# A change to a kernel

A Trainium2 kernel in raw Bass. Each change is traced through the code before it is run; then its result is given, and at the end why.

## The inputs

From the reference program:

~~~python
D_MODEL = 1024
BATCH = 1
SEQ = 256
DEPTH = 2
DEC_BATCH = 8
DEC_SEQ = 8
PAST_LEN = 2048
PAGE_SIZE = 128
D_MIX = D_MODEL
D_SSD = D_MIX // 2
SSD_HEAD_DIM = 64
N_SSD_HEADS = D_SSD // SSD_HEAD_DIM
N_SSD_GROUPS = 2
SSD_HEADS_PER_GROUP = N_SSD_HEADS // N_SSD_GROUPS
D_STATE = 128
CONV_W = 4
CONV_DIM = D_SSD + 2 * N_SSD_GROUPS * D_STATE
D_ATTN = D_MIX - D_SSD
HEAD_DIM = 64
N_Q_HEADS = D_ATTN // HEAD_DIM
N_KV_HEADS = 2
Q_PER_KV = N_Q_HEADS // N_KV_HEADS
KV_DIM = N_KV_HEADS * HEAD_DIM
WINDOW = 128
BLOCK = 128
ROPE_THETA = 10000.0
N_META = 16
META_PAD = (-N_META) % BLOCK
IN_DIM = D_SSD + CONV_DIM + N_SSD_HEADS + D_ATTN + 2 * KV_DIM
D_FF = 2816
N_EXPERTS = 8
TOP_K = 2
MOE_BLOCK = 128
N_DENSE = (DEPTH + 1) // 2
N_MOE = DEPTH // 2
EPS = 1e-6
NEG = -1e30
ATTN_SCALE = HEAD_DIM ** -0.5
kernel_name = 'hymba_ssd_swa_sink_moe_step'
~~~

The reference program's inputs, by name, type and shape:

~~~text
x_prompt: float32 [1, 256, 1024]
x_sample: float32 [8, 8, 1024]
state_ssm: float32 [2, 8, 8, 64, 128]
state_conv: float32 [2, 8, 3, 1024]
cache_meta_k: float32 [2, 8, 16, 2, 64]
cache_meta_v: float32 [2, 8, 16, 2, 64]
cache_win_k: float32 [2, 8, 128, 2, 64]
cache_win_v: float32 [2, 8, 128, 2, 64]
meta_tokens: float32 [16, 1024]
norm_mix_w: float32 [2, 1024]
w_in: float32 [2, 1024, 2312]
conv_w: float32 [2, 4, 1024]
conv_b: float32 [2, 1024]
dt_bias: float32 [2, 8]
a_log: float32 [2, 8]
d_skip: float32 [2, 8]
ssd_norm_w: float32 [2, 512]
q_norm_w: float32 [2, 64]
k_norm_w: float32 [2, 64]
sinks: float32 [2, 8]
attn_norm_w: float32 [2, 512]
w_out: float32 [2, 1024, 1024]
norm_ffn_w: float32 [2, 1024]
w_gate: float32 [1, 1024, 2816]
w_up: float32 [1, 1024, 2816]
w_down: float32 [1, 2816, 1024]
w_router: float32 [1, 1024, 8]
moe_w_gate: float32 [1, 8, 1024, 2816]
moe_w_up: float32 [1, 8, 1024, 2816]
moe_w_down: float32 [1, 8, 2816, 1024]
~~~

## The kernel

This version passes the check below. Parts that the changes do not touch are left out, as marked.

~~~python
from contextlib import ExitStack
import numpy as np
import concourse.bass as bass
from concourse import mybir
F32 = mybir.dt.float32
U32 = mybir.dt.uint32
I32 = mybir.dt.int32
ALU = mybir.AluOpType
ACT = mybir.ActivationFunctionType
AX = mybir.AxisListType
D = 1024
DK = D // 128
LAYERS = 2
META, SEQ = 16, 256
NP = META + SEQ
SB, ST = 8, 8
NT = NP + SB * ST
TILES = ((0, 128), (128, 128), (256, NT - 256))
# ... lines 19 to 21 left out
NCONV = NPAD - 3
S0 = NP + 3
WIN = 128
# ... lines 25 to 33 stand in the diff
RING, SLAB = 11, 2048
GU_SLABS = FC
DOWN_SLABS = FC // 2
FFN_SLABS = GU_SLABS + DOWN_SLABS
IN_SLABS, OUT_SLABS = 10, 4
FOLDED = (0, 6, 3, 6)
# ... lines 40 to 51 left out
def constants():
# ... lines 53 to 57 left out
    def rows(a):
        return np.pad(a, ((0, 128 - a.shape[0]), (0, 0)))
    parts = {"ident": np.eye(128, dtype=np.float32)}
# ... lines 61 to 84 left out
    last = np.concatenate([(j <= i) & (i - j < WIN), np.ones((128, META), bool)], 1)
    parts["mask_c"] = mask(last | (r % 32 >= NP - 256))
    tq, bq = r % ST, r // 32
    w, m, n = np.arange(WIN)[None, :], np.arange(4 * META)[None, :], np.arange(NT - 256)[None, :] - (NP - 256)
    new = [(n >= 0) & (n // ST == bq + 4 * half) & (n % ST <= tq) for half in range(2)]
    parts["mask_s"] = mask(np.concatenate([new[0], np.broadcast_to(w > tq, (128, WIN)), m // META == bq, new[1]], 1))
# ... lines 91 to 96 stand in the diff
        n += a.shape[1]
    return np.ascontiguousarray(np.concatenate(list(parts.values()), 1), dtype=np.float32), at
CONST, CONST_AT = constants()
def bc(ap, axis, n):
    a = ap.unsqueeze(axis)
    shape = list(a.shape)
    shape[axis] = n
    return a.to_broadcast(shape)
GROUP = 4
# ... lines 106 to 111 left out
def weight_loads(a, l):
# ... lines 113 to 116 left out
    rows = w.rearrange("(k p) n -> p k n", p=128)
# ... lines 118 to 120 left out
    for part in range(2):
# ... lines 122 to 147 left out
def hymba_step(nc, a, o):
# ... lines 149 to 158 left out
    with scope:
        def sb(name, cols, dt=F32, rows=128):
            return scope.enter_context(nc.sbuf_tensor(name, [rows, cols], dt))
        def sem(name):
            return scope.enter_context(nc.semaphore(name))
        bank = [scope.enter_context(nc.psum_tensor(f"bank{i}", [128, 512], F32)) for i in range(8)]
# ... lines 165 to 168 left out
        params = sb("params", 128)
        small = sb("small", 512)
        arena_cols = 20736
        arena = sb("arena", arena_cols)
        index8 = sb("index8", 24, U32)
        row_of = sb("row_of", 6, I32)
        more_of = sb("more_of", 6, I32)
# ... lines 176 to 182 stand in the diff
            at, n = CONST_AT[name]
            return const[:, at:at + n]
        ident, halves, turn, cosT, sinT, iota = (C(x) for x in ("ident", "halves", "turn", "cos", "sin", "iota"))
        upper, lower = C("upper"), C("lower")
# ... lines 187 to 260 left out
        squares = [arena[:, at9:at9 + DK * NT].rearrange("p (k t) -> p k t", k=DK) for at9 in (9 * NT + DK * RAWC + DK * NPAD, 9 * NT + DK * RAWC)]
        squares = [squares[0], squares[1], squares[0], squares[0]]
        hidT = arena[:, 0:FC * NT].rearrange("p (f t) -> p f t", f=FC)
        gate_s = [arena[:, FC * NT + i * NT:FC * NT + (i + 1) * NT] for i in range(2)]
# ... lines 265 to 273 stand in the diff
        last_pick = arena[:, 11300:11300 + 3 * SLOTS].rearrange("p (i s) -> p i s", i=3)
        last_rows = arena[0:SLOTS, 8608:8608 + NT]
# ... lines 276 to 284 stand in the diff
            return route[:, i:i + n].rearrange("p (i e) -> p i e", e=w)
        sm = [0]
# ... lines 287 to 310 left out
        ones = sb("ones", 128)
# ... lines 312 to 346 left out
        gu_psum, silu_ready, hid_ready, down_psum = sem("gu_psum"), sem("silu_ready"), sem("hid_ready"), sem("down_psum")
        logit_psum, chosen, gates_exp, count_psum, placed = (sem(x) for x in ("logit_psum", "chosen", "gates_exp", "count_psum", "placed"))
        router_ready, raw_psum, raw_kept, xtok_act = (sem(x) for x in ("router_ready", "raw_psum", "raw_kept", "xtok_act"))
        xg_psum, xg_ready = sem("xg_psum"), sem("xg_ready")
        rows_blank, rows_scattered, xrows_here = (sem(x) for x in ("rows_blank", "rows_scattered", "xrows_here"))
        yT_psum, yT_ready, y_psum, ytok_ready, ytok_free, y_stored = (sem(x) for x in ("yT_psum", "yT_ready", "y_psum", "ytok_ready", "ytok_free", "y_stored"))
        y_here = [sem(f"y_here{i}") for i in range(3)]
        xtok_psum, summed, tokens_stored = (sem(x) for x in ("xtok_psum", "summed", "tokens_stored"))
        last_picked, last_psum, last_ready, last_added = (sem(x) for x in ("last_picked", "last_psum", "last_ready", "last_added"))
# ... lines 356 to 365 left out
        def _(sp):
            xp, xs, mt = a["x_prompt"][0], a["x_sample"].rearrange("b t d -> (b t) d"), a["meta_tokens"]
            sp.dma_start(xtok_in[0:META, 0, :], mt).then_inc(tokens_here, 16)
            sp.dma_start(xtok_in[META:128, 0, :], xp[0:112, :]).then_inc(tokens_here, 16)
            sp.dma_start(xtok_in[:, 1, :], xp[112:240, :]).then_inc(tokens_here, 16)
            sp.dma_start(xtok_in[0:16, 2, :], xp[240:256, :]).then_inc(tokens_here, 16)
            sp.dma_start(xtok_in[16:80, 2, :], xs).then_inc(tokens_here, 16)
            for n, loads in enumerate(fixed):
                if n == 4:
                    sp.dma_start(const[:, 128:], a["const"][:, 128:]).then_inc(const_here, 16)
                if n >= RING:
# ... lines 377 to 390 stand in the diff
                        which, k0, nk, c0, cols = gu_slab(j)
                        w = (a["moe_w_gate"], a["moe_w_up"])[which]
                        dst = slots[s].rearrange("p (k n) -> p k n", k=nk)
                        src = w[0, e, 128 * k0:128 * (k0 + nk), c0:c0 + cols].rearrange("(k p) n -> p k n", p=128)
                    else:
                        r0 = 256 * (j - GU_SLABS)
# ... lines 397 to 407 stand in the diff
                sp.dma_start(yp[0:112, :], x_tok[META:128, 0, :]).then_inc(tokens_stored, 16)
                sp.wait_ge(summed, done + 2)
                sp.dma_start(yp[112:240, :], x_tok[:, 1, :]).then_inc(tokens_stored, 16)
                sp.wait_ge(summed, done + 3)
                sp.dma_start(yp[240:256, :], x_tok[0:16, 2, :]).then_inc(tokens_stored, 16)
# ... lines 413 to 423 stand in the diff
        def _(pool):
            pool.memset(ones[:, :], 1.0).then_inc(set_up, 1)
# ... lines 426 to 428 left out
            with nc.allow_non_contiguous_dma(reason="small tables"):
                def fold_squares(n):
                    sq = squares[n]
                    for k in range(1, FOLDED[n] + 1):
# ... lines 433 to 435 left out
                        nc.gpsimd.tensor_tensor(sq[:, 0, :], sq[:, 0, :], sq[:, k, :], ALU.add).then_inc(squares_added, 1)
# ... lines 437 to 459 left out
                for l in range(LAYERS):
                    if l:
                        pool.wait_ge(hid_ready, 1)
# ... lines 463 to 487 left out
                    for name, t in (("k", ktok), ("v", vtok)):
                        def rows(ap):
                            return ap.rearrange("w g d -> w (g d)")
                        pool.dma_start(rows(o[f"p_meta_{name}"][l, 0]), t[0:META, 0, :]).then_inc(outputs_stored, 16)
                        pool.dma_start(rows(o[f"p_win_{name}"][l, 0, 0:112]), t[16:128, 1, :]).then_inc(outputs_stored, 16)
                        pool.dma_start(rows(o[f"p_win_{name}"][l, 0, 112:128]), t[0:16, 2, :]).then_inc(outputs_stored, 16)
                        for b in range(SB):
                            pool.dma_start(rows(o[f"s_win_{name}"][l, b, WIN - ST:WIN]), t[16 + 8 * b:24 + 8 * b, 2, :]).then_inc(outputs_stored, 16)
                    def load_states(pr):
                        pool.dma_start(h0[pr], a["state_ssm"][l, :, 2 * pr:2 * pr + 2].rearrange("b h p n -> (h p) b n")).then_inc(h0_here[pr], 16)
                    def batch_blocks(g):
                        nc.gpsimd.tensor_tensor(Bexp[0:80, :, :], bc(Btok[0:80, 2, 128 * g:128 * g + 128], 1, SB), bc(C("batch")[0:80, :], 2, 128), ALU.mult).then_inc(Bexp_ready, 1)
# ... lines 500 to 509 left out
                    if l:
# ... lines 511 to 515 left out
                        nc.gpsimd.tensor_tensor(router[:, :, 0:EXPERTS], wdt, bc(params[:, r0:r0 + DK], 2, EXPERTS), ALU.mult).then_inc(router_ready, 1)
                    pool.wait_ge(tok_ready, 5 * l + 2)
                    batch_blocks(0)
                    for pr in range(4):
# ... lines 520 to 524 left out
                            batch_blocks(1)
                        pool.wait_ge(sstate_ready, 2 * (n + 1))
# ... lines 527 to 533 stand in the diff
                        if i or c:
# ... lines 535 to 543 stand in the diff
                    for i, (t0, n) in enumerate(TILES):
                        for c in range(2):
                            if paced:
                                pool.wait_ge(gu_psum, 2 * FC + 2 * GROUPS * (EXPERTS - 1) + 7 + 2 * i + c)
# ... lines 548 to 563 stand in the diff
            pool.wait_ge(outputs_stored, 16 * LAYERS * (2 + 2 * (3 + SB)))
            pool.wait_ge(kv_stored, 32 * LAYERS)
# ... lines 566 to 568 left out
        def _(pe):
# ... lines 570 to 576 left out
            def half_rows(i, half):
                t0, n = TILES[i]
                where = bank[((2, 5, 4), (6, 1, 2))[half][i]]
# ... lines 580 to 582 left out
            def norm_sums(n):
                first = FOLDED[n]
# ... lines 585 to 603 left out
            for l in range(LAYERS):
# ... lines 605 to 867 left out
                def token_rows(out, chunks, i):
                    t0, n = TILES[i]
# ... lines 870 to 1052 left out
                if l == 0:
# ... lines 1054 to 1071 left out
                    for half in range(2):
                        for f in range(FC):
# ... lines 1074 to 1077 left out
                            pe.wait_ge(hid_ready, f + 1)
                            for i in range(4):
                                if half and f == 0:
                                    pe.wait_ge(xT_ready, 16 + i + 1)
                                if blk == 0 and i == 3:
                                    pe.wait_ge(hid_ready, FC - 1)
# ... lines 1084 to 1091 left out
            pe.wait_ge(chosen, 1)
            m = R(0)
            for j in range(3):
                nj = TILES[j][1]
                for i in range(j, 3):
                    n = TILES[i][1]
                    after = lower[0:n, LOFF[1] + 128:LOFF[1] + 128 + nj] if i == j else ones[0:n, 0:nj]
                    ins = mm(bank[7][0:nj, 32 + 8 * j:40 + 8 * j], after, m[0:n, i, :], start=(i == j), stop=(i == 2))
            ins.then_inc(count_psum, 1)
            pe.wait_ge(rstd_ready, 4)
            for i, (t0, n) in enumerate(TILES):
# ... lines 1103 to 1108 stand in the diff
            pe.wait_ge(placed, 1)
# ... lines 1110 to 1132 stand in the diff
                        pe.wait_ge(hid_ready, k * GROUPS + (FC + g - 1))
                    elif g == 1 and not first:
                        pe.wait_ge(ytok_ready, 2 * k)
                    for w in range(2):
                        into = bank[((3, 4), (2, 7))[g % 2][w]]
                        held = [4 * g + 2 * w, 4 * g + 2 * w + 1] if nf == GROUP else [WIDE + w]
                        for j in held:
                            which, k0, nk, c0, cols = gu_slab(j)
                            s = (MOE0 + j) % RING
                            pe.wait_ge(slab_here[s], k * (16 * FFN_SLABS // RING) + (fixed_seen[s] + 16 * (j // RING + 1)))
                            weights = slots[s].rearrange("p (k n) -> p k n", k=nk)
# ... lines 1144 to 1151 stand in the diff
                            owed[0] += 1
                        ins.then_inc(gu_psum, 1)
# ... lines 1154 to 1160 stand in the diff
                    s = (MOE0 + j) % RING
                    if f % 2 == 0:
                        pe.wait_ge(slab_here[s], k * (16 * FFN_SLABS // RING) + (fixed_seen[s] + 16 * (j // RING + 1)))
                    if f % GROUP == 0:
                        pe.wait_ge(hid_ready, k * GROUPS + (FC + f // GROUP + 1))
# ... lines 1166 to 1173 stand in the diff
                        elif c < DK - 1:
                            pay(ins)
# ... lines 1176 to 1206 stand in the diff
            def link(ins):
                step[0] += 1
                ins.then_inc(act_step, 1)
                act.wait_ge(act_step, step[0])
# ... lines 1211 to 1215 left out
            with nc.allow_non_contiguous_dma(reason="small tables"):
                act.dma_start(ident, a["const"][:, 0:128]).then_inc(ident_here, 16)
                prow = conv_[:, 128:256]
                for l in range(LAYERS):
                    r = PARAM_ROWS * l
                    def row(r0, n, src):
# ... lines 1222 to 1230 left out
            def half_rows(i, half):
                act.wait_ge(xtok_psum, 3 * half + i + 1)
                n = TILES[i][1]
                f(x_tok[0:n, i, 512 * half:512 * half + 512], bank[((2, 5, 4), (6, 1, 2))[half][i]][0:n, :], ACT.Copy).then_inc(xtok_act, 1)
            def norm(n, out):
# ... lines 1236 to 1242 left out
                f(out, out, ACT.Exp, scale=-0.5).then_inc(rstd_ready, 1)
            for l in range(LAYERS):
# ... lines 1245 to 1376 left out
                def decays(pr):
                    if pr >= 2:
                        act.wait_ge(ypair_psum, 4 * l + pr - 1)
                    for hh in range(2):
                        h = 2 * pr + hh
                        R, E = decay_rows[:, NT * hh:NT * hh + NT], decay[h % 4]
# ... lines 1383 to 1391 left out
                def states_turned(pr):
# ... lines 1393 to 1395 left out
                    f(h0T[pr % 2][:, 0:4, :], bank[2][:, :].rearrange("p (b n) -> p b n", b=4), ACT.Copy).then_inc(h0T_act, 1)
                def group_norm(g):
# ... lines 1398 to 1403 left out
                    f(rstd_m, rstd_m, ACT.Exp, scale=-0.5).then_inc(mixrstd_ready, 1)
# ... lines 1405 to 1411 left out
                f(rstd_m[:, 0:80], rstd_m[:, 0:80], ACT.Exp, scale=-0.5).then_inc(mixrstd_ready, 1)
# ... lines 1413 to 1425 left out
                if l == 0:
                    silu_table()
                    for c in range(FC):
                        act.wait_ge(gu_psum, 2 * c + 1)
                        if c >= 2:
                            act.wait_ge(hid_ready, c - 1)
                        f(gate_s[c % 2], bank[1 + c % 2][:, 0:NT], ACT.Silu).then_inc(silu_ready, 1)
            for i, half in ((1, 0), (2, 0), (0, 1), (1, 1), (2, 1)):
# ... lines 1434 to 1470 stand in the diff
            step = [0]
            def link(ins):
                step[0] += 1
                ins.then_inc(dve_step, 1)
                dve.wait_ge(dve_step, step[0])
# ... lines 1476 to 1487 left out
            for l in range(LAYERS):
# ... lines 1489 to 1797 left out
                if l == 0:
# ... lines 1799 to 1802 left out
                    for c in range(FC):
                        dve.wait_ge(silu_ready, c + 1)
                        dve.wait_ge(gu_psum, 2 * c + 2)
                        v.tensor_tensor(hidT[:, c, :], gate_s[c % 2], bank[3 + c % 2][:, 0:NT], ALU.mult).then_inc(hid_ready, 1)
                    for i in range(DK):
                        dve.wait_ge(down_psum, i + 1)
                        v.tensor_tensor(xT[:, i, :], xT[:, i, :], bank[(5, 6, 7, 1)[i % 4]][:, 0:NT], ALU.add).then_inc(xT_ready, 1)
# ... lines 1810 to 1824 left out
            lg, top, oh1, oh2, gate, mm_ = R(24), R(48), R(104), R(128), R(152), R(0)
# ... lines 1826 to 1832 left out
            v.tensor_scalar(which[:, 0, :], idx[:, 0, 0:2], nowhere, None, ALU.add)
            link(v.tensor_copy(which[:, 1:3, :], idx[:, 1:3, 0:2]))
            iota8 = bc(iota[:, 0:8], 1, 3)
            v.tensor_tensor(oh1, iota8, which[:, :, 0:1].to_broadcast([128, 3, 8]), ALU.is_equal)
            link(v.tensor_tensor(oh2, iota8, which[:, :, 1:2].to_broadcast([128, 3, 8]), ALU.is_equal))
# ... lines 1838 to 1845 stand in the diff
            dve.wait_ge(count_psum, 2)
# ... lines 1847 to 1861 stand in the diff
            sel = route[:, 300:348].rearrange("p (i c e) -> p i c e", i=3, c=2)
            v.tensor_tensor(sel[:, :, 0, :], row, oh1, ALU.mult)
            link(v.tensor_tensor(sel[:, :, 1, :], row, oh2, ALU.mult))
            link(v.tensor_reduce(route[:, 384:390], route[:, 300:348].rearrange("p (i e) -> p i e", e=8), AX.X, ALU.add))
            link(v.tensor_tensor(route[:, 384:386], route[:, 384:386], aside, ALU.add))
            v.tensor_copy(row_of[:, :], route[:, 384:390]).then_inc(placed, 1)
            dve.wait_ge(router_here, 32)
            dve.wait_ge(xtok_act, 6)
            for i, (t0, n) in enumerate(TILES):
                v.scalar_tensor_tensor(out=hn_tok[0:n, i, :], in0=x_tok[0:n, i, :], scalar=rstd_t[0:n, i:i + 1], in1=w_row[0:n, :], op0=ALU.mult, op1=ALU.mult).then_inc(hn_ready, 1)
            dve.wait_ge(gates_exp, 1)
# ... lines 1873 to 1884 stand in the diff
                if c == 0:
# ... lines 1886 to 1916 stand in the diff
                    cols = slice(512 * half, 512 * half + 512)
                    ins = v.tensor_tensor(x_tok[0:n, i, cols], x_tok[0:n, i, cols], bank[(3, 4, 5, 6, 2, 7)[2 * i + half]][0:n, :], ALU.add)
                    if half == 0:
# ... lines 1920 to 1934 stand in the diff
                dve.wait_ge(tokens_stored, 16 * 4)
                for i in range(3):
# ... lines 1937 to 1954 left out
    arrays, ins, outs = {}, {}, {}
# ... lines 1956 to 1958 left out
        ins[name] = nc.dram_tensor(f"in_{name}", x.shape, F32, kind="ExternalInput").ap()
# ... lines 1960 to 1966 left out
~~~

## The check

Each version is built for the chip and then run in the instruction-level simulator with its race detector on. The run must end, and the outputs must be finite and agree with the reference within bounds. A version can fail by a data race, a semaphore race, a deadlock, NaN or inf, wrong values, a read of memory that it has not written, or a refusal by the build. The simulator fills memory that was never written with NaN and refuses most reads of bytes that still belong to an earlier tile.

## Change 1, to the kernel above

~~~diff
--- before.py
+++ after.py
@@ -25,9 +25,13 @@
 FF = 2816
 FC = FF // 128
 EXPERTS = 8
-SLOTS = 108
+SLOTS = 112
 ROUTED = NT - META
-PASSES = -(-ROUTED // SLOTS)
+PASSES = 3
+ROWS_OF_RANK = (108, 112, 100, 96, 90, 86, 82, 78)
+RANK_AT = (0, 7, 1, 6, 2, 5, 4, 3)
+ROWS_AT = tuple(ROWS_OF_RANK[r] for r in RANK_AT)
+FIRST_KEY = 4096.0
 EPS = 1e-6
 NEG = -1e30
 PAST = 2048
@@ -91,6 +95,13 @@
     parts["batch"] = rows(np.concatenate([np.zeros((NP - 256, SB)), np.kron(np.eye(SB), np.ones((ST, 1)))]).astype(np.float32))
     parts["iota"] = np.tile(np.arange(128, dtype=np.float32), (128, 1))
     parts["expert"] = (np.arange(128)[:, None] % 32 == np.arange(EXPERTS)[None, :]).astype(np.float32)
+    rank = np.zeros((128, 24), np.float32)
+    rank[:, 0:8] = -np.arange(8)
+    rank[:, 0] = FIRST_KEY
+    rank[:, 8:16] = ROWS_OF_RANK
+    rank[:, 16:24] = 8 * rank[:, 8:16]
+    rank[:, 16] += FIRST_KEY
+    parts["rank"] = rank
     at, n = {}, 0
     for name, a in parts.items():
         at[name] = (n, a.shape[1])
@@ -176,7 +187,8 @@
         head_sums_kept = nc.dram_tensor("head_sums_kept", [LAYERS, HEADS, NT], F32, kind="Internal").ap()
         xg_rows = nc.dram_tensor("xg_rows", [(PASSES * EXPERTS + 1) * SLOTS, D], F32, kind="Internal").ap()
         y_rows = nc.dram_tensor("y_rows", [(PASSES * EXPERTS + 1) * SLOTS, D], F32, kind="Internal").ap()
-        crowded = sb("crowded", 1, I32)
+        crowded = sb("crowded", 1 + EXPERTS, I32)
+        order_of = sb("order_of", EXPERTS, U32)
         router_ = sb("router", 32 * DK)
         router = router_[:, :].rearrange("p (k n) -> p k n", k=DK)
         def C(name):
@@ -265,9 +277,8 @@
         rstd_f = rstd_m
         hn_tok = arena[:, 0:3072].rearrange("p (i n) -> p i n", i=3)
         x_tok = arena[:, 3072:6144].rearrange("p (i n) -> p i n", i=3)
-        hid = arena[:, 6144:6144 + FC * SLOTS].rearrange("p (f s) -> p f s", f=FC)
+        hid_ = arena[:, 6144:6144 + FC * SLOTS]
         xg_ = arena[:, 8944:8944 + DK * SLOTS]
-        xg = xg_.rearrange("p (k s) -> p k s", k=DK)
         ytok = arena[0:SLOTS, 9840:9840 + D]
         yT = arena[:, 10864:10864 + DK * SLOTS]
         pick = arena[:, 10864:10864 + 3 * SLOTS].rearrange("p (i s) -> p i s", i=3)
@@ -276,9 +287,10 @@
         xrows = arena[0:SLOTS, 13300:13300 + D]
         blank = arena[0:SLOTS, 10440:10440 + D]
         ysum = arena[:, 14400:14400 + 6 * D].rearrange("p (i c n) -> p i c n", i=3, c=2)
-        gsil = [arena[:, 11760 + GROUP * SLOTS * i:11760 + GROUP * SLOTS * (i + 1)].rearrange("p (f s) -> p f s", f=GROUP) for i in range(2)]
+        gsil = [arena[:, 11760 + GROUP * SLOTS * i:11760 + GROUP * SLOTS * (i + 1)] for i in range(2)]
         route = arena[:, 12700:13100]
         w_row = arena[:, 14400:14400 + D]
+        ranks = arena[:, 13120:13248]
         logitsT = arena[:, 13300:13300 + NT]
         rstd_t = arena[:, 13110:13113]
         def R(i, n=24, w=8):
@@ -377,14 +389,14 @@
                     sp.wait_ge(slab_free, n - RING + 1)
                 for rows, view, src in loads:
                     sp.dma_start(view(slab(n)[rows, :]), src).then_inc(slab_here[n % RING], 16)
-            def expert_rows(k):
+            def expert_rows(k, where):
                 sp.wait_ge(rows_scattered, 16 * 3 * 2)
                 sp.wait_ge(xg_psum, 2 * k + 4)
-                sp.dma_start(xrows, xg_rows[SLOTS:, :].rearrange("(k s) d -> k s d", s=SLOTS)[k]).then_inc(xrows_here, 16)
-            def expert_slabs(k, e, rows=True):
+                sp.dma_start(xrows, xg_rows.rearrange("(k s) d -> k s d", s=SLOTS)[where]).then_inc(xrows_here, 16)
+            def expert_slabs(k, e, rows_at):
                 for j in range(FFN_SLABS):
-                    if j == 18 and rows:
-                        expert_rows(k)
+                    if j == 18 and rows_at is not None:
+                        expert_rows(k, rows_at)
                     s = (MOE0 + j) % RING
                     sp.wait_ge(slab_free, k * FFN_SLABS + (MOE0 + j - RING + 1))
                     if j < GU_SLABS:
@@ -397,11 +409,14 @@
                         dst = slots[s].rearrange("p (r n) -> p r n", r=2)
                         src = a["moe_w_down"][0, e, r0:r0 + 256, :].rearrange("(r p) n -> p r n", p=128)
                     sp.dma_start(dst, src).then_inc(slab_here[s], 16)
-            with sp.Fori(0, EXPERTS - 1) as e:
-                expert_slabs(e, e)
-            expert_slabs(EXPERTS - 1, EXPERTS - 1, rows=False)
-            sp.wait_ge(placed, 2)
-            fullest = sp.value_load(crowded[0:1, 0:1], min_val=0, max_val=NT)
+            for k in range(EXPERTS):
+                if k:
+                    sp.wait_ge(placed, 3)
+                    e = sp.value_load(crowded[0:1, 1 + RANK_AT[k]:2 + RANK_AT[k]], min_val=0, max_val=EXPERTS - 1)
+                else:
+                    e = 0
+                expert_slabs(k, e, RANK_AT[k + 1] if k < EXPERTS - 1 else None)
+            fullest = sp.value_load(crowded[0:1, 0:1], min_val=0, max_val=8 * NT)
             yp, ys = o["y_prompt"][0], o["y_sample"].rearrange("b t d -> (b t) d")
             def outputs(done):
                 sp.wait_ge(summed, done + 1)
@@ -413,11 +428,11 @@
                 sp.dma_start(ys, x_tok[16:80, 2, :]).then_inc(tokens_stored, 16)
             outputs(0)
             sp.wait_ge(tokens_stored, 16 * 4)
-            with sp.If(fullest > SLOTS):
-                expert_rows(EXPERTS - 1)
+            with sp.If(fullest > 0):
+                expert_rows(EXPERTS - 1, EXPERTS)
                 with sp.Fori(1, PASSES) as b:
                     with sp.Fori(0, EXPERTS) as e:
-                        expert_slabs(b * EXPERTS + e, e)
+                        expert_slabs(b * EXPERTS + e, e, b * EXPERTS + e + 1)
                 outputs(3)
                 sp.wait_ge(tokens_stored, 16 * 8)
         @block.gpsimd
@@ -527,7 +542,7 @@
                         pool.dma_start(o["s_ssm"][l, :, 2 * pr:2 * pr + 2].rearrange("b h p n -> (h p) b n"), h0[pr]).then_inc(states_stored[n % 2], 16)
                     fold_squares(2 * l + 1)
                 pool.dma_start(w_row, a["norm_ffn_w"][1].partition_broadcast(128)).then_inc(router_here, 16)
-                pool.wait_ge(placed, 3)
+                pool.wait_ge(placed, 4)
                 pool.wait_ge(hn_ready, 27)
                 for i, (t0, n) in enumerate(TILES):
                     for c in range(2):
@@ -535,9 +550,9 @@
                             pool.wait_ge(gu_psum, 2 * FC + 2 * i + c)
                         pool.indirect_dma_start(out=xg_rows, out_offset=bass.IndirectOffsetOnAxis(ap=row_of[0:n, 2 * i + c:2 * i + c + 1], axis=0),
                                                 in_=hn_tok[0:n, i, :], in_offset=None).then_inc(rows_scattered, 16)
-                def expert_rows(k, stored):
+                def expert_rows(k, where, stored):
                     pool.wait_ge(ytok_ready, 2 * k + 2)
-                    pool.dma_start(y_rows.rearrange("(k s) d -> k s d", s=SLOTS)[k], ytok).then_inc(y_stored, 16)
+                    pool.dma_start(y_rows.rearrange("(k s) d -> k s d", s=SLOTS)[where], ytok).then_inc(y_stored, 16)
                     pool.wait_ge(y_stored, 16 * stored + 16)
                     pool.sem_inc(ytok_free, 1)
                 def rows_back(rows, paced=False):
@@ -548,16 +563,16 @@
                             pool.indirect_dma_start(out=ysum[0:n, i, c, :], out_offset=None, in_=y_rows,
                                                     in_offset=bass.IndirectOffsetOnAxis(ap=rows[0:n, 2 * i + c:2 * i + c + 1], axis=0)).then_inc(y_here[i], 16)
                 pool.sem_inc(ytok_free, 1)
-                with pool.Fori(0, EXPERTS - 1) as e:
-                    expert_rows(e, e)
+                for k in range(EXPERTS - 1):
+                    expert_rows(k, RANK_AT[k], k)
                 rows_back(row_of, paced=True)
                 pool.sem_inc(ytok_free, 1)
-                fullest = pool.value_load(crowded[0:1, 0:1], min_val=0, max_val=NT)
-                with pool.If(fullest > SLOTS):
+                fullest = pool.value_load(crowded[0:1, 0:1], min_val=0, max_val=8 * NT)
+                with pool.If(fullest > 0):
                     with pool.Fori(1, PASSES) as b:
                         with pool.Fori(0, EXPERTS) as e:
-                            expert_rows(b * EXPERTS + e, b * EXPERTS + e - 1)
-                    pool.wait_ge(placed, 4)
+                            expert_rows(b * EXPERTS + e, b * EXPERTS + e, b * EXPERTS + e - 1)
+                    pool.wait_ge(placed, 5)
                     rows_back(more_of)
                     for i in range(3):
                         pool.wait_ge(y_here[i], 64)
@@ -1103,6 +1118,10 @@
                 ins = mm(bank[0][0:n, 400 + i:401 + i], rstd_f[0:1, t0:t0 + n], ones[0:1, 0:1], start=True, stop=True)
             ins.then_inc(count_psum, 1)
             half_rows(0, 1)
+            for i in range(3):
+                n = TILES[i][1]
+                ins = mm(bank[3][:, 0:8], ones[0:n, :], m[0:n, i, :], start=(i == 0), stop=(i == 2))
+            ins.then_inc(count_psum, 1)
             half_rows(1, 1)
             pe.wait_ge(xtok_act, 1)
             half_rows(2, 1)
@@ -1110,23 +1129,27 @@
             for c in range(DK):
                 if c % 4 == 0:
                     pe.wait_ge(xtok_act, 3 + 3 * (c // 4))
+                if c == 6:
+                    pe.wait_ge(placed, 2)
                 for i, (t0, n) in enumerate(TILES):
-                    ins = mm(bank[(0, 5, 4, 3)[c // 2]][:, SLOTS * (c % 2):SLOTS * (c % 2) + SLOTS], x_tok[0:n, i, 128 * c:128 * c + 128], pick[0:n, i, :], start=(i == 0), stop=(i == 2))
+                    ins = mm(bank[(0, 5, 4, 3)[c // 2]][:, ROWS_AT[0] * (c % 2):ROWS_AT[0] * (c % 2) + ROWS_AT[0]], x_tok[0:n, i, 128 * c:128 * c + 128], pick[0:n, i, 0:ROWS_AT[0]], start=(i == 0), stop=(i == 2))
                     if i < 2:
                         pay(ins)
                 if c % 2:
                     ins.then_inc(xg_psum, 1)
             pe.wait_ge(placed, 2)
-            def turn_rows(k):
+            def turn_rows(k, rows):
                 pe.wait_ge(xrows_here, 16 * k + 16)
                 for c in range(DK):
-                    ins = nc.tensor.transpose(bank[c // 4][:, SLOTS * (c % 4):SLOTS * (c % 4) + SLOTS], xrows[:, 128 * c:128 * c + 128], ident[0:SLOTS, 0:SLOTS])
+                    ins = nc.tensor.transpose(bank[c // 4][:, rows * (c % 4):rows * (c % 4) + rows], xrows[0:rows, 128 * c:128 * c + 128], ident[0:rows, 0:rows])
                     if c % 4 == 3:
                         ins.then_inc(xg_psum, 1)
                     else:
                         pay(ins)
-            def expert_pass(k, first=False, last=False):
+            def expert_pass(k, rows, rows_next, first=False):
                 pe.wait_ge(xg_ready, 2 * k + 2)
+                xg = xg_[:, 0:DK * rows].rearrange("p (k s) -> p k s", k=DK)
+                hid = hid_[:, 0:FC * rows].rearrange("p (f s) -> p f s", f=FC)
                 for g in range(GROUPS):
                     nf = min(GROUP, FC - GROUP * g)
                     if g >= 2:
@@ -1144,8 +1167,8 @@
                             for fi in range(nf):
                                 for c in range(nk):
                                     for half in range(2):
-                                        rows, col = slice(64 * half, 64 * half + 64), 128 * fi + 64 * half
-                                        ins = mm(into[rows, SLOTS * fi:SLOTS * fi + SLOTS], weights[:, c, col:col + 64], xg[:, k0 + c, :],
+                                        part, col = slice(64 * half, 64 * half + 64), 128 * fi + 64 * half
+                                        ins = mm(into[part, rows * fi:rows * fi + rows], weights[:, c, col:col + 64], xg[:, k0 + c, :],
                                                  start=(k0 + c == 0 and fi == 0), stop=(k0 + c == DK - 1), skip_group_check=True)
                                     if fi < nf - 1 or c < nk - 1:
                                         pay(ins)
@@ -1154,7 +1177,7 @@
                 if first:
                     pe.wait_ge(last_picked, 1)
                     for i, (t0, n) in enumerate(TILES):
-                        ins = nc.tensor.transpose(bank[0][0:SLOTS, t0:t0 + n], last_pick[0:n, i, :], ident[0:n, 0:n])
+                        ins = nc.tensor.transpose(bank[0][0:ROWS_AT[-1], t0:t0 + n], last_pick[0:n, i, 0:ROWS_AT[-1]], ident[0:n, 0:n])
                     ins.then_inc(last_psum, 1)
                 for f in range(FC):
                     j = GU_SLABS + f // 2
@@ -1166,8 +1189,8 @@
                     weights = slots[s].rearrange("p (r n) -> p r n", r=2)[:, f % 2, :]
                     for c in range(DK):
                         for half in range(2):
-                            rows, col = slice(64 * half, 64 * half + 64), 128 * c + 64 * half
-                            ins = mm(bank[5 + c // 4][rows, SLOTS * (c % 4):SLOTS * (c % 4) + SLOTS], weights[:, col:col + 64], hid[:, f, :],
+                            part, col = slice(64 * half, 64 * half + 64), 128 * c + 64 * half
+                            ins = mm(bank[5 + c // 4][part, rows * (c % 4):rows * (c % 4) + rows], weights[:, col:col + 64], hid[:, f, :],
                                      start=(f == 0 and c % 4 == 0), stop=(f == FC - 1), skip_group_check=True)
                         if f == FC - 1 and c % 4 == 3:
                             ins.then_inc(yT_psum, 1)
@@ -1176,31 +1199,32 @@
                     owed[0] += f % 2
                 if first:
                     pe.wait_ge(last_ready, 1)
-                if not last:
-                    turn_rows(k)
+                if rows_next:
+                    turn_rows(k, rows_next)
                 pe.wait_ge(ytok_free, k + 1)
                 pe.wait_ge(yT_ready, 2 * k + 2)
                 for c in range(DK):
-                    ins = nc.tensor.transpose(bank[(2, 7)[c // 4]][0:SLOTS, 128 * (c % 4):128 * (c % 4) + 128], yT[:, SLOTS * c:SLOTS * c + SLOTS], ident)
+                    ins = nc.tensor.transpose(bank[(2, 7)[c // 4]][0:rows, 128 * (c % 4):128 * (c % 4) + 128], yT[:, rows * c:rows * c + rows], ident)
                     if c % 4 == 3:
                         ins.then_inc(y_psum, 1)
                     else:
                         pay(ins)
                 assert owed[0] == 0
-            fullest = pe.value_load(crowded[0:1, 0:1], min_val=0, max_val=NT)
-            for e in range(EXPERTS):
-                expert_pass(e, e == 0, e == EXPERTS - 1)
+            for k in range(EXPERTS):
+                expert_pass(k, ROWS_AT[k], ROWS_AT[k + 1] if k < EXPERTS - 1 else 0, first=(k == 0))
             pe.wait_ge(ytok_ready, 2 * EXPERTS)
             for i, (t0, n) in enumerate(TILES):
                 for half in range(2):
-                    mm(bank[(3, 4, 5, 6, 2, 7)[2 * i + half]][0:n, :], last_rows[:, t0:t0 + n], ytok[:, 512 * half:512 * half + 512], start=True, stop=True).then_inc(last_psum, 1)
-            with pe.If(fullest > SLOTS):
+                    mm(bank[(3, 4, 5, 6, 2, 7)[2 * i + half]][0:n, :], last_rows[0:ROWS_AT[-1], t0:t0 + n], ytok[0:ROWS_AT[-1], 512 * half:512 * half + 512], start=True, stop=True).then_inc(last_psum, 1)
+            pe.wait_ge(placed, 3)
+            fullest = pe.value_load(crowded[0:1, 0:1], min_val=0, max_val=8 * NT)
+            with pe.If(fullest > 0):
                 pe.wait_ge(last_added, 3)
                 pe.wait_ge(summed, 3)
-                turn_rows(EXPERTS - 1)
+                turn_rows(EXPERTS - 1, SLOTS)
                 with pe.Fori(1, PASSES) as b:
                     with pe.Fori(0, EXPERTS) as e:
-                        expert_pass(b * EXPERTS + e)
+                        expert_pass(b * EXPERTS + e, SLOTS, SLOTS)
         @block.scalar
         def _(act):
             step = [0]
@@ -1434,37 +1458,36 @@
                 half_rows(i, half)
             act.wait_ge(chosen, 2)
             f(R(96, 3, 1)[:, :, 0], R(96, 3, 1)[:, :, 0], ACT.Exp).then_inc(gates_exp, 1)
-            def rows_turned(k):
+            def rows_turned(k, rows):
                 act.wait_ge(xg_psum, 2 * k + 5)
-                f(xg_[:, 0:4 * SLOTS], bank[0][:, 0:4 * SLOTS], ACT.Copy).then_inc(xg_ready, 1)
-            def expert_pass(k, last=False):
+                f(xg_[:, 0:4 * rows], bank[0][:, 0:4 * rows], ACT.Copy).then_inc(xg_ready, 1)
+            def expert_pass(k, rows, rows_next):
                 for g in range(GROUPS):
                     nf = min(GROUP, FC - GROUP * g)
                     act.wait_ge(gu_psum, 2 * k * GROUPS + (2 * FC + 2 * g + 1))
                     act.wait_ge(hid_ready, k * GROUPS + (FC + g - 1))
-                    f(gsil[g % 2][:, 0:nf, :], bank[(3, 2)[g % 2]][:, 0:nf * SLOTS].rearrange("p (f s) -> p f s", f=nf), ACT.Silu).then_inc(silu_ready, 1)
+                    f(gsil[g % 2][:, 0:nf * rows], bank[(3, 2)[g % 2]][:, 0:nf * rows], ACT.Silu).then_inc(silu_ready, 1)
                 act.wait_ge(yT_psum, 2 * k + 1)
-                f(yT[:, 0:4 * SLOTS], bank[5][:, 0:4 * SLOTS], ACT.Copy).then_inc(yT_ready, 1)
-                if not last:
-                    rows_turned(k)
+                f(yT[:, 0:4 * rows], bank[5][:, 0:4 * rows], ACT.Copy).then_inc(yT_ready, 1)
+                if rows_next:
+                    rows_turned(k, rows_next)
                 act.wait_ge(y_psum, 2 * k + 1)
-                f(ytok[:, 0:512], bank[2][0:SLOTS, :], ACT.Copy).then_inc(ytok_ready, 1)
+                f(ytok[0:rows, 0:512], bank[2][0:rows, :], ACT.Copy).then_inc(ytok_ready, 1)
             silu_table()
             for c in range(DK):
                 act.wait_ge(xg_psum, c // 2 + 1)
                 p = PARAM_ROWS + R_FFN + c
-                ins = f(xg[:, c, :], bank[(0, 5, 4, 3)[c // 2]][:, SLOTS * (c % 2):SLOTS * (c % 2) + SLOTS], ACT.Identity, scale=params[:, p:p + 1])
+                ins = f(xg_[:, ROWS_AT[0] * c:ROWS_AT[0] * c + ROWS_AT[0]], bank[(0, 5, 4, 3)[c // 2]][:, ROWS_AT[0] * (c % 2):ROWS_AT[0] * (c % 2) + ROWS_AT[0]], ACT.Identity, scale=params[:, p:p + 1])
             ins.then_inc(xg_ready, 2)
-            act.wait_ge(placed, 2)
-            with act.Fori(0, EXPERTS - 1) as e:
-                expert_pass(e)
-            expert_pass(EXPERTS - 1, last=True)
-            fullest = act.value_load(crowded[0:1, 0:1], min_val=0, max_val=NT)
-            with act.If(fullest > SLOTS):
-                rows_turned(EXPERTS - 1)
+            for k in range(EXPERTS):
+                expert_pass(k, ROWS_AT[k], ROWS_AT[k + 1] if k < EXPERTS - 1 else 0)
+            act.wait_ge(placed, 3)
+            fullest = act.value_load(crowded[0:1, 0:1], min_val=0, max_val=8 * NT)
+            with act.If(fullest > 0):
+                rows_turned(EXPERTS - 1, SLOTS)
                 with act.Fori(1, PASSES) as b:
                     with act.Fori(0, EXPERTS) as e:
-                        expert_pass(b * EXPERTS + e)
+                        expert_pass(b * EXPERTS + e, SLOTS, SLOTS)
         @block.vector
         def _(dve):
             v = nc.vector
@@ -1838,8 +1861,10 @@
             v.tensor_tensor(mm_, oh1, oh2, ALU.add).then_inc(chosen, 1)
             ex, g1, g2 = R(96, 3, 1), R(100, 3, 1), R(88, 3, 1)
             link(v.tensor_tensor(ex, top[:, :, 1:2], top[:, :, 0:1], ALU.subtract))
-            base, row, over, slot0 = R(200), R(224), R(248), R(176)
-            link(v.tensor_scalar(base, iota8, float(SLOTS), None, ALU.mult))
+            row, over, slot0 = R(224), R(248), R(176)
+            total, key, sorted_key, rank, room, moved, is_last, base = (ranks[:, 8 * i:8 * i + 8] for i in range(8))
+            above, at_rank = (x.rearrange("p (e r) -> p e r", e=8) for x in (ranks[:, 64:128], route[:, 300:364]))
+            tie, rows_of_rank, fullest_key = (C("rank")[:, 8 * i:8 * i + 8] for i in range(3))
             dve.wait_ge(count_psum, 1)
             v.scalar_tensor_tensor(out=gate[:, 0:2, :], in0=bank[7][:, 32:48].rearrange("p (i e) -> p i e", i=2), scalar=1.0, in1=mm_[:, 0:2, :], op0=ALU.add, op1=ALU.mult)
             link(v.scalar_tensor_tensor(out=gate[0:80, 2, :], in0=bank[7][0:80, 48:56], scalar=1.0, in1=mm_[0:80, 2, :], op0=ALU.add, op1=ALU.mult))
@@ -1847,15 +1872,37 @@
             v.tensor_copy(rstd_t[:, 0:2], bank[0][:, 400:402])
             link(v.tensor_copy(rstd_t[0:80, 2:3], bank[0][0:80, 402:403]))
             for i, (t0, n) in enumerate(TILES):
-                ins = v.tensor_scalar(pick[0:n, i, :], iota[0:n, 1:SLOTS + 1], gate[0:n, i, 0:1], rstd_t[0:n, i:i + 1], ALU.is_equal, ALU.mult)
+                ins = v.tensor_scalar(pick[0:n, i, 0:ROWS_AT[0]], iota[0:n, 1:ROWS_AT[0] + 1], gate[0:n, i, 0:1], rstd_t[0:n, i:i + 1], ALU.is_equal, ALU.mult)
             ins.then_inc(placed, 1)
             v.tensor_copy(slot0[:, 0:2, :], bank[7][:, 32:48].rearrange("p (i e) -> p i e", i=2))
-            link(v.tensor_copy(slot0[0:80, 2, :], bank[7][0:80, 48:56]))
-            link(v.tensor_tensor(route[0:1, 350:358], slot0[0:1, 0, :], mm_[0:1, 0, :], ALU.add))
-            link(v.tensor_reduce(route[0:1, 380:381], route[0:1, 350:358], AX.X, ALU.max))
+            v.tensor_copy(slot0[0:80, 2, :], bank[7][0:80, 48:56])
+            dve.wait_ge(count_psum, 3)
+            link(v.tensor_copy(total, bank[3][:, 0:8]))
+            v.tensor_tensor(ex, ex, rstd_t.unsqueeze(2), ALU.mult).then_inc(chosen, 1)
+            link(v.scalar_tensor_tensor(out=key, in0=total, scalar=8.0, in1=tie, op0=ALU.mult, op1=ALU.add))
+            v.tensor_tensor(above, bc(key, 1, 8), bc(key, 2, 8), ALU.is_gt).then_inc(placed, 1)
+            link(v.max(sorted_key, key))
+            link(v.max_index(order_of[:, :], sorted_key, key))
+            v.tensor_copy(crowded[0:1, 1:1 + EXPERTS], order_of[0:1, :])
+            link(v.tensor_tensor(sorted_key[0:1, :], sorted_key[0:1, :], fullest_key[0:1, :], ALU.subtract))
+            link(v.tensor_reduce(route[0:1, 380:381], sorted_key[0:1, :], AX.X, ALU.max))
+            link(v.tensor_scalar(route[0:1, 380:381], route[0:1, 380:381], 0.0, None, ALU.max))
             v.tensor_copy(crowded[0:1, 0:1], route[0:1, 380:381]).then_inc(placed, 1)
-            v.tensor_tensor(ex, ex, rstd_t.unsqueeze(2), ALU.mult).then_inc(chosen, 1)
-            link(v.tensor_tensor(row, slot0, base, ALU.add))
+            link(v.tensor_reduce(rank, above, AX.X, ALU.add))
+            link(v.tensor_tensor(at_rank, bc(iota[:, 0:8], 1, 8), bc(rank, 2, 8), ALU.is_equal))
+            link(v.tensor_tensor(at_rank, at_rank, bc(rows_of_rank, 1, 8), ALU.mult))
+            link(v.tensor_reduce(room, at_rank, AX.X, ALU.add))
+            link(v.tensor_tensor(over, slot0, bc(room, 1, 3), ALU.is_ge))
+            v.tensor_scalar(room, room, -1.0, float(SLOTS), ALU.mult, ALU.add)
+            v.tensor_scalar(is_last, rank, float(RANK_AT[-1]), None, ALU.is_equal)
+            link(v.tensor_tensor(moved, iota[:, 0:8], rank, ALU.subtract))
+            v.tensor_scalar(base, rank, float(SLOTS), None, ALU.mult)
+            link(v.scalar_tensor_tensor(out=moved, in0=moved, scalar=float(SLOTS), in1=room, op0=ALU.mult, op1=ALU.add))
+            link(v.tensor_tensor(row, slot0, bc(base, 1, 3), ALU.add))
+            v.tensor_tensor(lg, over, bc(moved, 1, 3), ALU.mult)
+            link(v.tensor_tensor(over, over, bc(room, 1, 3), ALU.mult))
+            v.tensor_tensor(row, row, lg, ALU.add)
+            link(v.tensor_tensor(slot0, slot0, over, ALU.add))
             for b in range(1, PASSES):
                 link(v.tensor_scalar(over, slot0, float(SLOTS * b), float(SLOTS * (EXPERTS - 1)), ALU.is_ge, ALU.mult))
                 link(v.tensor_tensor(row, row, over, ALU.add))
@@ -1873,12 +1920,16 @@
             link(v.tensor_scalar(g1, ex, 1.0, None, ALU.add))
             link(v.reciprocal(g1, g1))
             link(v.tensor_tensor(g2, ex, g1, ALU.mult))
-            g_last = [route[:, 350 + 3 * i:353 + 3 * i] for i in range(3)]
-            v.tensor_tensor(g_last[0], oh1[:, :, EXPERTS - 1], g1[:, :, 0], ALU.mult)
-            link(v.tensor_tensor(g_last[1], oh2[:, :, EXPERTS - 1], g2[:, :, 0], ALU.mult))
-            link(v.tensor_tensor(g_last[2], g_last[0], g_last[1], ALU.add))
+            slot_last, g_last = route[:, 350:353], route[:, 353:356]
+            v.tensor_tensor(lg, oh1, g1.to_broadcast([128, 3, 8]), ALU.mult)
+            link(v.tensor_tensor(top, oh2, g2.to_broadcast([128, 3, 8]), ALU.mult))
+            v.tensor_tensor(over, gate, bc(is_last, 1, 3), ALU.mult)
+            link(v.tensor_tensor(lg, lg, top, ALU.add))
+            v.tensor_reduce(slot_last, over, AX.X, ALU.add)
+            link(v.tensor_tensor(lg, lg, bc(is_last, 1, 3), ALU.mult))
+            link(v.tensor_reduce(g_last, lg, AX.X, ALU.add))
             for i, (t0, n) in enumerate(TILES):
-                ins = v.tensor_scalar(last_pick[0:n, i, :], iota[0:n, 1:SLOTS + 1], gate[0:n, i, EXPERTS - 1:EXPERTS], g_last[2][0:n, i:i + 1], ALU.is_equal, ALU.mult)
+                ins = v.tensor_scalar(last_pick[0:n, i, 0:ROWS_AT[-1]], iota[0:n, 1:ROWS_AT[-1] + 1], slot_last[0:n, i:i + 1], g_last[0:n, i:i + 1], ALU.is_equal, ALU.mult)
             ins.then_inc(last_picked, 1)
             def weighted_rows(i, c, ready):
                 n = TILES[i][1]
@@ -1886,31 +1937,29 @@
                     dve.wait_ge(y_here[i], ready)
                 g = (g1, g2)[c]
                 return v.scalar_tensor_tensor(out=x_tok[0:n, i, :], in0=ysum[0:n, i, c, :], scalar=g[0:n, i, :], in1=x_tok[0:n, i, :], op0=ALU.mult, op1=ALU.add)
-            def rows_turned(k):
+            def rows_turned(k, rows):
                 dve.wait_ge(xg_psum, 2 * k + 6)
-                v.tensor_copy(xg_[:, 4 * SLOTS:8 * SLOTS], bank[1][:, 0:4 * SLOTS]).then_inc(xg_ready, 1)
-            def expert_pass(k, first=False, last=False):
+                v.tensor_copy(xg_[:, 4 * rows:8 * rows], bank[1][:, 0:4 * rows]).then_inc(xg_ready, 1)
+            def expert_pass(k, rows, rows_next, first=False, last=False):
                 for g in range(GROUPS):
                     nf = min(GROUP, FC - GROUP * g)
                     dve.wait_ge(silu_ready, k * GROUPS + (FC + g + 1))
                     dve.wait_ge(gu_psum, 2 * k * GROUPS + (2 * FC + 2 * g + 2))
-                    v.tensor_tensor(hid[:, GROUP * g:GROUP * g + nf, :], gsil[g % 2][:, 0:nf, :], bank[(4, 7)[g % 2]][:, 0:nf * SLOTS].rearrange("p (f s) -> p f s", f=nf), ALU.mult).then_inc(hid_ready, 1)
+                    v.tensor_tensor(hid_[:, GROUP * rows * g:GROUP * rows * g + nf * rows], gsil[g % 2][:, 0:nf * rows], bank[(4, 7)[g % 2]][:, 0:nf * rows], ALU.mult).then_inc(hid_ready, 1)
                     if last and 2 <= g < 5:
                         for c in range(2):
                             link(weighted_rows(g - 2, c, 32))
                 if first:
                     dve.wait_ge(last_psum, 1)
-                    v.tensor_copy(last_rows, bank[0][0:SLOTS, 0:NT]).then_inc(last_ready, 1)
+                    v.tensor_copy(last_rows[0:ROWS_AT[-1], :], bank[0][0:ROWS_AT[-1], 0:NT]).then_inc(last_ready, 1)
                 dve.wait_ge(yT_psum, 2 * k + 2)
-                v.tensor_copy(yT[:, 4 * SLOTS:8 * SLOTS], bank[6][:, 0:4 * SLOTS]).then_inc(yT_ready, 1)
-                if not last:
-                    rows_turned(k)
+                v.tensor_copy(yT[:, 4 * rows:8 * rows], bank[6][:, 0:4 * rows]).then_inc(yT_ready, 1)
+                if rows_next:
+                    rows_turned(k, rows_next)
                 dve.wait_ge(y_psum, 2 * k + 2)
-                v.tensor_copy(ytok[:, 512:1024], bank[7][0:SLOTS, :]).then_inc(ytok_ready, 1)
-            expert_pass(0, first=True)
-            with dve.Fori(1, EXPERTS - 1) as e:
-                expert_pass(e)
-            expert_pass(EXPERTS - 1, last=True)
+                v.tensor_copy(ytok[0:rows, 512:1024], bank[7][0:rows, :]).then_inc(ytok_ready, 1)
+            for k in range(EXPERTS):
+                expert_pass(k, ROWS_AT[k], ROWS_AT[k + 1] if k < EXPERTS - 1 else 0, first=(k == 0), last=(k == EXPERTS - 1))
             for i, (t0, n) in enumerate(TILES):
                 for half in range(2):
                     dve.wait_ge(last_psum, 2 + 2 * i + half)
@@ -1920,15 +1969,15 @@
                         ins.then_inc(last_added, 1)
                     else:
                         ins.then_inc(summed, 1)
-            fullest = dve.value_load(crowded[0:1, 0:1], min_val=0, max_val=NT)
-            with dve.If(fullest > SLOTS):
-                rows_turned(EXPERTS - 1)
+            fullest = dve.value_load(crowded[0:1, 0:1], min_val=0, max_val=8 * NT)
+            with dve.If(fullest > 0):
+                rows_turned(EXPERTS - 1, SLOTS)
                 with dve.Fori(1, PASSES) as b:
                     with dve.Fori(0, EXPERTS) as e:
-                        expert_pass(b * EXPERTS + e)
+                        expert_pass(b * EXPERTS + e, SLOTS, SLOTS)
                 rows, main, past = route[:, 384:390], route[:, 360:366], route[:, 366:372]
                 link(v.tensor_scalar(main, rows, float(EXPERTS * SLOTS), None, ALU.is_lt))
-                link(v.tensor_scalar(past, rows, float(-(EXPERTS - 1) * SLOTS), None, ALU.add))
+                link(v.tensor_scalar(past, rows, float(-RANK_AT[-1] * SLOTS), None, ALU.add))
                 link(v.tensor_tensor(past, past, main, ALU.mult))
                 link(v.tensor_tensor(rows, rows, past, ALU.subtract))
                 v.tensor_copy(more_of[:, :], rows).then_inc(placed, 1)
~~~

### Trace

1. The hunks, in order.
- Constants: `SLOTS` 108→112, `PASSES` stays 3, `ROWS_AT` = (108, 78, 112, 82, 100, 86, 90, 96).
- `const` gains the 24-column `rank` table.
- `crowded` grows to 9 columns; `order_of` is new.
- `hid_` and `gsil` become flat; `ranks` = arena 13120..13248 is new.
- SP: expert loop unrolled, expert read from `crowded`, `xg_rows` block `RANK_AT[k+1]`, wait `placed` 3.
- Pool: waits `placed` 4 and 5, `y_rows` block `RANK_AT[k]`.
- PE: totals matmul into `bank[3][:, 0:8]` (`count_psum` 3), wait `placed` 2 at c = 6, per-pass `rows`, `value_load` moved.
- ACT: per-pass `rows`, `placed` wait moved behind the loop.
- DVE: ranking, row formula, one more `placed` increment, `last_pick` by rank, `past` constant.

2. Does 112 fit the fixed arena offsets? `hid_` ends at 6144+22·112 = 8608, where `last_rows` starts. `xg_` 8944+896 = 9840 meets `ytok`. `yT` 10864+896 = 11760 meets `gsil`, which ends at 12656, below `route` (12700). `pick` ends at 11200, below `last_pick` (11300..11636). `ranks` lies between `rstd_t` (ends 13113) and 13300. PSUM use that grows with `SLOTS` is at most 4·112 = 448 of 512 columns. The other SBUF growth is under 200 bytes per partition.

3. The `placed` count. DVE increments: 1 `pick`, 2 `above`, 3 `crowded[0:1, 0:1]`, 4 `row_of`, 5 `more_of`. A `link` separates each from the next. Pool needs `row_of` (4) and `more_of` (5). SP, PE and ACT load `crowded` after `placed` 3. The copy into `crowded[0:1, 1:9]` precedes three links and then increment 3, so that wait covers it. Every shifted number matches its producer.

4. Bank 3. Can the totals collide with the `xg` matmuls at c = 6, 7? DVE does `dve.wait_ge(count_psum, 3)` and `link(v.tensor_copy(total, bank[3][:, 0:8]))` before increment 2, and PE has `if c == 6: pe.wait_ge(placed, 2)`. Before the new write, the printed reader of bank 3 is the dense `hidT` product, which DVE runs ahead of `chosen` 1. The router's PSUM lines are left out. Bank 7: the `slot0` copies precede the `total` link, and the kept `pe.wait_ge(placed, 2)` stands before `expert_pass` writes bank 7.

5. Is there a cycle? `count_psum` 3 is raised before PE waits on `xtok_act` or `placed`. `chosen` 2 now follows `count_psum` 3, and ACT reaches that wait after its `half_rows`, none of which precede the totals as a PE dependency in the printed lines. SP k = 0 uses `e = 0`; at j = 18 it waits `rows_scattered` 96, which follows `placed` 4, so the k = 1 wait on `placed` 3 is already met. `slab_free` and `slab_here` arithmetic depends on k alone, 33 slabs and 48 per pass, for k = 0..7.

6. Ranking values. `key` = 8·total + tie. Expert 0 gets +4096 against at most 8·336 = 2688 elsewhere, so it is rank 0, matching `e = 0` and `gate[.., 0:1]`. The others get −e, so keys are distinct. `above[e, r]` = key[r] > key[e], so the sum is the descending rank, and `order_of[rank]` is the expert. `fullest` for rank ≥ 1 is 8·total − e − 8·rows: total = rows+1 gives 8−e ≥ 1, total = rows gives −e, clamped to 0. Rank 0 gives 8·(total−108). The overflow test is exact and within `8 * NT`.

7. Row formula. Without overflow, row = rank·112 + slot. SP reads block `RANK_AT[k+1]` and, on the next trip, loads the weights of `crowded[1 + RANK_AT[k+1]]`; Pool stores pass k to block `RANK_AT[k]`. Trip k = 1: rank 7, 78 rows, block 7. Trip k = 7: rank 3, 96 rows, `is_last`. Overflow, e = 2, rank 5, room 86, slot 86: row = 86+560+(−336+26) = 336; `slot0` becomes 112; b = 1 adds 784; row 1120 = block 10 = 8+e, which the extra pass serves with `expert_slabs(b * EXPERTS + e, e, ...)`. The indices agree.

8. DVE neighbours. Reads after writes: `total`, `key`, `sorted_key`, `order_of`, `rank`, `at_rank`, `room`, `over` are linked before use. The unlinked `room`, `is_last`, `base`, `lg`, `row` writes each have a link on a following instruction before their first read. `over` from `gate` is read after `link(lg + top)`. One unlinked pair shares bytes: `v.tensor_tensor(lg, over, ...)` reads `over`, and the next instruction overwrites it. The Trainium skill ("PSUM — Partial Sum Buffer") states that VectorE's queue is strict FIFO, and "VectorE: DVE Perf Modes" warns only of read-after-write on one engine. This pair is write-after-read with the reader issued first; how the detector counts it the Trainium skill does not say. All operands start at partition 0 and take at most one PSUM input.

9. Variable `rows` between passes. `xg_` is rewritten with `rows_next` after `xg_psum`, raised by transposes that follow that pass's gate matmuls on PE. ACT covers 0:4r and DVE 4r:8r, disjoint for every r, and PE views `0:DK*rows`. `hid_` group g starts at 4·rows·g, matching `hid[:, f, :]`. `yT` is read as `rows * c`. `last_rows[0:96]` meets `ytok[0:96]`, both written.

10. Reads wider than the new writes. Pool stores all 112 rows of `ytok`, while pass 0 writes 108. Rows 108..111 hold earlier arena contents; their writers sit at offsets that are left out. Tokens of expert 0 without overflow gather only rows below 108, so those rows reach no output. `over = gate · is_last` reads `gate[80:128, 2]`, which the printed lines do not write; only rows `0:n` of the result are consumed.

11. The unstored `y_rows` block moves from 7 to 3. `rows_back(row_of)` gathers block 3 for the rank-3 expert, and `past` points at row 336; both need zeros there. The DMA from `blank` that raises `rows_blank` is left out, so its extent cannot be read. Coverage of block 3 is open; no printed line breaks it.

12. Weighing. The printed lines show no fault that is certain. Possible ones, by weight: block 3 of `y_rows` not blanked (NaN into `x_tok`), the write-after-read on `over`, and register use by seven SP `value_load`s in unrolled code. The first and third rest on unseen lines or builder behaviour. The riskiest new printed access is the bank 3 totals against the `xg` matmuls, closed by `pe.wait_ge(placed, 2)` at c = 6. The forecast is a pass, with moderate confidence.

Verdict before the run: it passes the check (chance of passing: 57 in 100).

### Result

The version passed the check. It also gave the right result on a Trainium2 chip.

## Why change 1 passed

A near version failed with a data race:

~~~text
PsumBankConflict: PSUM bank conflict (core 0): DVE READ(bank7) and the earlier PE WRITE(bank7) both use PSUM bank 7, partitions 0-31, and nothing orders them: the earlier instruction is PE instruction #1893 and engine DVE is only synchronized with PE instructions through #1883.
Prior Instruction I-4626 :  PE Matmult out=[dt.float32@bank7_set+56:[[512, 128], [1, 8]]] in=[dt.float32@arena_set+12716:[[20736, 80], [1, 8]], dt.float32@ones_set:[[128, 80], [1, 128]]] start_tensor_calc=False stop_tensor_calc=True tile_size=(128, 128) tile_position=(0, 0)  update:S[count_psum]++1
[cut]
~~~

From that version to this one:

~~~diff
--- before.py
+++ after.py
@@ -1121,5 +1121,5 @@
             for i in range(3):
                 n = TILES[i][1]
-                ins = mm(bank[7][:, 56:64], ones[0:n, :], m[0:n, i, :], start=(i == 0), stop=(i == 2))
+                ins = mm(bank[3][:, 0:8], ones[0:n, :], m[0:n, i, :], start=(i == 0), stop=(i == 2))
             ins.then_inc(count_psum, 1)
             half_rows(1, 1)
@@ -1130,4 +1130,6 @@
                 if c % 4 == 0:
                     pe.wait_ge(xtok_act, 3 + 3 * (c // 4))
+                if c == 6:
+                    pe.wait_ge(placed, 2)
                 for i, (t0, n) in enumerate(TILES):
                     ins = mm(bank[(0, 5, 4, 3)[c // 2]][:, ROWS_AT[0] * (c % 2):ROWS_AT[0] * (c % 2) + ROWS_AT[0]], x_tok[0:n, i, 128 * c:128 * c + 128], pick[0:n, i, 0:ROWS_AT[0]], start=(i == 0), stop=(i == 2))
@@ -1876,5 +1878,5 @@
             v.tensor_copy(slot0[0:80, 2, :], bank[7][0:80, 48:56])
             dve.wait_ge(count_psum, 3)
-            link(v.tensor_copy(total, bank[7][:, 56:64]))
+            link(v.tensor_copy(total, bank[3][:, 0:8]))
             v.tensor_tensor(ex, ex, rstd_t.unsqueeze(2), ALU.mult).then_inc(chosen, 1)
             link(v.scalar_tensor_tensor(out=key, in0=total, scalar=8.0, in1=tie, op0=ALU.mult, op1=ALU.add))
~~~

The easiest place to break was the PSUM target of the new totals matmul, `mm(..., ones[0:n, :], m[0:n, i, :], ...)`. The near version wrote it to `bank[7][:, 56:64]`. DVE reads `bank[7][:, 32:48]` and `bank[7][0:80, 48:56]` for `gate` after `count_psum` 1 and for `slot0` after `count_psum` 2, while the totals are the increment that takes `count_psum` to 3, so neither wait orders those reads against them. The message names the write (`bank7_set+56`, 8 columns, `ones_set`, `count_psum`++1); the read's own line is cut, but it follows the write, which PE issues behind `chosen` 1, and these are DVE's only bank 7 reads between `chosen` 1 and `dve.wait_ge(count_psum, 3)`.

Disjoint columns do not help. The Trainium skill ("PSUM — Partial Sum Buffer") states that two engines on one bank and quadrant collide even at different addresses, with an error status and wrong read data on trn2. The message applies the same rule.

The passing version writes `bank[3][:, 0:8]`, so the bank 7 reads meet no PE write until `expert_pass`, behind `pe.wait_ge(placed, 2)`. Bank 3 is written again by the `xg` matmuls at c = 6 and 7. DVE reads it in `link(v.tensor_copy(total, bank[3][:, 0:8]))` after `dve.wait_ge(count_psum, 3)`, and raises `placed` to 2 only on the later `above` instruction; `if c == 6: pe.wait_ge(placed, 2)` holds PE until then. Bank 3 without that wait was not run.

The trace in hindsight. Step 4 decided it: it paired the read of `bank[3][:, 0:8]` with `if c == 6: pe.wait_ge(placed, 2)`.

Step 4's check of earlier bank 3 users, step 10's rows 108..111 of `ytok` and `gate[80:128, 2]`, and step 11's blanking of `y_rows` block 3 rested on left-out lines. The result settles these for the test's inputs, together with the unlinked pair on `over` (not reported by the detector) and the seven SP `value_load`s (built). Whether the inputs enter `If(fullest > 0)` is not printed, so step 7's overflow row 1120 stands on arithmetic alone.

To carry over. When a change adds a small matmul into spare columns of a PSUM bank, list every ScalarE and VectorE access to that bank and quadrant, not to those columns, and find the wait that orders each against the new write. After moving it to another bank, check that the next PE write to that bank waits for the new reader.
